# A change to a kernel

A Trainium2 kernel in raw Bass. Each change is traced through the code before it is run; then its result is given, and at the end why.

## The inputs

From the reference program:

~~~python
D_MODEL = 1024
BATCH = 1
SEQ = 1024
DEPTH = 2
CHUNK = 64
N_META = 16
N_A_LAYERS = DEPTH // 2
N_B_LAYERS = DEPTH - N_A_LAYERS
GDN_HEADS = 8
GDN_HEAD_DIM = 128
GDN_WIDTH = GDN_HEADS * GDN_HEAD_DIM
CONV_WIDTH = 4
SB_HEADS = 16
SB_HEAD_DIM = 64
SB_WIDTH = SB_HEADS * SB_HEAD_DIM
SB_BLOCK = 128
D_FF = -(-(8 * D_MODEL) // (3 * 256)) * 256
GDN_IN_COLS = 4 * GDN_WIDTH + 2 * GDN_HEADS
EPS = 1e-6
kernel_name = "yoco_gdn_stickbreaking_hybrid"
_drawn_inputs = setup_inputs
def setup_inputs(seed: int = 0) -> dict:
    key = jax.random.key(seed)
    ks = jax.random.split(key, 20)
    f32 = jnp.float32
    dense = lambda k, shape, fan_in: jax.random.normal(k, shape, f32) * (fan_in ** -0.5)
    gain = lambda k, shape: 1.0 + 0.02 * jax.random.normal(k, shape, f32)
    dt = jnp.exp(jax.random.uniform(ks[5], (N_A_LAYERS, GDN_HEADS), f32, math.log(1e-3), math.log(1e-1)))
    return {
        "x": jax.random.normal(ks[0], (BATCH, SEQ, D_MODEL), f32),
        "meta_tokens": jax.random.normal(ks[1], (N_META, D_MODEL), f32),
        "gdn_norm_g": gain(ks[2], (N_A_LAYERS, D_MODEL)),
        "gdn_w_in": dense(ks[3], (N_A_LAYERS, D_MODEL, GDN_IN_COLS), D_MODEL),
        "gdn_conv_w": dense(ks[4], (N_A_LAYERS, CONV_WIDTH, 3 * GDN_WIDTH), CONV_WIDTH),
        "gdn_a_log": jnp.log(jax.random.uniform(ks[6], (N_A_LAYERS, GDN_HEADS), f32, 1.0, 16.0)),
        "gdn_dt_bias": dt + jnp.log(-jnp.expm1(-dt)),
        "gdn_onorm_g": gain(ks[7], (N_A_LAYERS, GDN_HEAD_DIM)),
        "gdn_w_out": dense(ks[8], (N_A_LAYERS, GDN_WIDTH, D_MODEL), GDN_WIDTH),
        "kv_norm_g": gain(ks[9], (D_MODEL,)),
        "w_kv": dense(ks[10], (D_MODEL, 2 * SB_WIDTH), D_MODEL),
        "sb_norm_g": gain(ks[11], (N_B_LAYERS, D_MODEL)),
        "sb_w_q": dense(ks[12], (N_B_LAYERS, D_MODEL, SB_WIDTH), D_MODEL),
        "sb_w_o": dense(ks[13], (N_B_LAYERS, SB_WIDTH, D_MODEL), SB_WIDTH),
        "ffn_norm_g": gain(ks[14], (DEPTH, D_MODEL)),
        "ffn_w_gate_up": dense(ks[15], (DEPTH, D_MODEL, 2 * D_FF), D_MODEL),
        "ffn_w_down": dense(ks[16], (DEPTH, D_FF, D_MODEL), D_FF),
        "final_norm_g": gain(ks[17], (D_MODEL,)),
    }
def setup_inputs(seed=0):
    import zlib
    import numpy as np
    out = dict(_drawn_inputs(seed))
    spreads = {}
    factors = {'gdn_onorm_g': 4.438,
     'kv_norm_g': 5.395,
     'sb_norm_g': 8.0,
     'ffn_norm_g': 3.021,
     'final_norm_g': 2.872}
    for name, (base, spread) in spreads.items():
        noise = np.random.default_rng([zlib.crc32(name.encode()), seed]).standard_normal(out[name].shape)
        drawn = base * np.exp(spread * noise) if base else spread * noise
        out[name] = __import__('jax').numpy.asarray(drawn.astype(out[name].dtype))
    for name, factor in factors.items():
        out[name] = (out[name] * factor).astype(out[name].dtype)
    return out
~~~

## The kernel

This version passes the check below. Parts that the changes do not touch are left out, as marked.

~~~python
import concourse.bass as bass
from concourse import mybir
from contextlib import ExitStack
F32 = mybir.dt.float32
F32R = mybir.dt.float32r
BF16 = mybir.dt.bfloat16
ALU = mybir.AluOpType
ACT = mybir.ActivationFunctionType
D = 1024
KT = D // 128
SEQ = 1024
META = 16
# ... lines 13 to 31 left out
FG = FF // 256
FIN0 = 9
class Phase:
    def __init__(self, jobs, ring, chunks, prev, mm_jobs=None):
        self.jobs, self.ring, self.chunks, self.nch = jobs, ring, chunks, len(chunks)
# ... lines 37 to 40 left out
    def used(self, s):
        return len(range(s, self.jobs, self.ring)) if s < self.ring else 0
# ... lines 43 to 67 left out
        j, u = divmod(U, NU)
        for g in range(len(TURNS[UNITS[u][1]])):
            no["P", U, g] = n
            n += 1
        if u in V_SLOT and j < PAIRS - 1:
            no["V", j + 1, V_SLOT[u]] = n
            n += 1
    return no
TURN_NO = turn_numbers()
def last_turn(U):
    return TURN_NO["P", U, len(TURNS[UNITS[U % NU][1]]) - 1]
def z_place(U):
    u = U % NU
    n = META + 128 * (UNITS[u][1] + 1)
    return {7: 232, 4: 184, 3: 1272}.get(UNITS[u][1], 0 if u % 2 == 0 else 1536), n
def z_pieces(U):
    z0, n = z_place(U)
    edges = [0] + [e - z0 for e in range(0, 4096, 512) if z0 < e < z0 + n] + [n]
    return list(zip(edges, edges[1:]))
X_OF = [0, 4, 1, 2, 5, 3, 6]
GP = 2 * FG
DOWN_K = [(0, 4), (4, 4), (8, 3)]
NP = GP + 4 * len(DOWN_K)
RING = (4, 5)
STEPS = [(p, i) for i in (0, 2, 6, 1, 3, 4, 5) for p in range(2)] + [(p, i) for p in range(2, GP) for i in range(7)]
for _p in range(GP, NP, 4):
    STEPS += [(p, i) for i in range(5) for p in (_p, _p + 1)] + [(p, i) for p in (_p, _p + 1) for i in (6, 5)]
    STEPS += [(p, i) for p in (_p + 2, _p + 3) for i in range(7)]
STEP_NO = {s: n for n, s in enumerate(STEPS)}
RAW_DONE = [max(STEP_NO[p, i] for i in range(7) if i != 5) for p in range(NP)]
REFILL_ORDER = [0, 1, 2, 3, 4, 6, 5]
BLOCKS = [(0, 0), (1, 0), (1, 1), (0, 1)]
KEPT = {0: 0, 1: 1, 6: 2, 3: 3, 2: 4, 5: 5, 4: 6}
def adds(p, i):
    if p < 2:
        return {0: [], 2: [((0, 0), (1, 0))], 6: [((0, 1), (1, 0))], 1: [((1, 1), (1, 0)), ((0, 1), (0, 1))],
                3: [((1, 1), (1, 1))], 4: [((1, 0), (1, 1))], 5: [((1, 1), (1, 1)), ((0, 1), (0, 1))]}[i]
    return {0: [], 1: [((0, 1), (1, 0))], 2: [((0, 0), (1, 0))], 3: [((1, 1), (0, 1))], 4: [((1, 0), (1, 1))],
            5: [((1, 1), (1, 1)), ((0, 1), (0, 1))], 6: [((0, 1), (0, 1))]}[i]
ADDS = [(p, i, w, r) for p, i in STEPS for w, r in adds(p, i)]
READ_FROM = [max([e + 1 for e in range(a) if ADDS[e][0] == v[0] and ADDS[e][2] == v[3]], default=0) for a, v in enumerate(ADDS)]
FIRST_ADD = {s: min([a for a, v in enumerate(ADDS) if v[:2] == s], default=None) for s in STEPS}
READ_OUT = [max([a + 1 for a, v in enumerate(ADDS) if STEP_NO[v[:2]] <= n], default=0) for n in range(len(STEPS))]
COMPLETE = {(p, b): max(a + 1 for a, v in enumerate(ADDS) if v[0] == p and v[2] == b) for p in range(NP) for b in BLOCKS}
COMPLETE_STEP = {(p, b): max(STEP_NO[v[:2]] for v in ADDS if v[0] == p and v[2] == b) for p in range(NP) for b in BLOCKS}
GATE_STEP = {k: 8 if k == (0, (0, 0)) else COMPLETE_STEP[k] for k in COMPLETE_STEP if k[0] < GP and k[0] % 2 == 0}
FINISH_AT = {}
for _p in range(0, GP, 2):
    for _n, _b in enumerate(BLOCKS):
        FINISH_AT.setdefault(GATE_STEP[_p, _b] + 3, []).append((_p, _n))
for _p in [p for p in range(NP) if p % 2 or p >= GP]:
    for _n, _b in enumerate(BLOCKS):
        _s = COMPLETE_STEP[_p, _b]
        FINISH_AT.setdefault(max(_s, GATE_STEP[0, _b] + 1) + 3 if _p == 1 else _s + (1 if _n else 2), []).append((_p, _n))
FINISH_AT[GATE_STEP[0, BLOCKS[2]] + 3] = [(0, 3), (1, 3)]
FINISH_AT[GATE_STEP[0, BLOCKS[2]] + 4] = [(0, 2), (1, 2)]
# ... lines 124 to 133 stand in the diff
TILE_ORDER = [0, 1, 2, 3, 4, 5, 7, 6]
def finished(g, n):
    return 4 * g + (n if g else (0, 1, 3, 2)[n]) + 1
def rated(g, n):
    return finished(g, n) - (1 if g else 0)
def tiles_of(p):
    return 4 if p < GP else DOWN_K[(p - GP) // 4][1]
def operand_of_step(n):
    p, i = STEPS[n]
    return ((p - GP) // 4, i) if p >= GP and (p - GP) % 4 == 0 else None
def ahead(n, ring):
    new = [n + ring - 1] if n > 1 else [5] if ring == 5 else []
    return [w for w in new if w < len(STEPS)]
def second_tiles(m, l):
    if m.layer:
        return [l - 4] if l >= 4 else []
    return {5: [0], 6: [1], 7: [2, 3]}.get(l, [])
Y_AT = {len(STEPS) - 5: [0, 1], len(STEPS) - 3: [2, 3], len(STEPS) - 2: [4, 5]}
REFILL_AT = {STEP_NO[GP + 4 * c, 0] + (-3, -1, 1, 2, 4, 5, 7)[o]: (c, i) for c in range(len(DOWN_K)) for o, i in enumerate(REFILL_ORDER)}
def trunk(nc, x, meta_tokens, gdn_norm_g, gdn_w_in, gdn_conv_w, gdn_a_log, gdn_dt_bias, gdn_onorm_g,
          gdn_w_out, kv_norm_g, w_kv, sb_norm_g, sb_w_q, sb_w_o, ffn_norm_g, ffn_w_gate_up,
          ffn_w_down, final_norm_g, out):
    ds = bass.ds
    s_in = nc.dram_tensor("s_in", (NC, 128, 32 * C), F32).ap()
    s_kh = nc.dram_tensor("s_kh", (8, 128, L), F32).ap()
    s_kl = nc.dram_tensor("s_kl", (8, 128, L), F32).ap()
    s_dv = nc.dram_tensor("s_dv", (8, 128, L), F32).ap()
    s_g = nc.dram_tensor("s_g", (NC, 8, C), F32).ap()
    s_r = nc.dram_tensor("s_r", (NC, 16, C), F32).ap()
    s_a = [nc.dram_tensor(f"s_a{i}", (FG, 7, 128, n // 2), F32).ap() for i, n in ((0, L), (1, SEQ))]
    s_qh = nc.dram_tensor("s_qh", (8, 128, SEQ), F32).ap()
    s_ql = nc.dram_tensor("s_ql", (8, 128, SEQ), F32).ap()
    s_in_w = s_in.rearrange("c p (t j) -> t p c j", t=32)
    w_in = gdn_w_in[0].rearrange("(k p) n -> p k n", p=128)
    w_go = gdn_w_out[0].rearrange("(k p) n -> p k n", p=128)
    w_kvv = w_kv.rearrange("(k p) n -> p k n", p=128)
    w_q = sb_w_q[0].rearrange("(k p) n -> p k n", p=128)
    w_o = sb_w_o[0].rearrange("(k p) n -> p k n", p=128)
    w_gu = [ffn_w_gate_up[i].rearrange("(k p) n -> p k n", p=128) for i in range(2)]
    w_dn = [ffn_w_down[i].rearrange("(t p) n -> t p n", p=128) for i in range(2)]
    w_dk = [ffn_w_down[i].rearrange("(t p) n -> p t n", p=128) for i in range(2)]
    ctx = ExitStack()
    with ctx:
        def sem(name):
            return ctx.enter_context(nc.semaphore(name))
        def keep(name, shape, dt=F32):
            return ctx.enter_context(nc.sbuf_tensor(name, shape, dt))
        hT = keep("hT", [128, KT, L])
        ident = keep("ident", [128, 128])
        ones = keep("ones", [128, 128])
        pvec = keep("pvec", [128, 121 + 24])
        epsc = keep("epsc", [128, 4])
        CONV, GN, ON, KVN, SBN, FN, FIN = 0, 96, 104, 105, 113, 121, 137
        class Mill:
            def __init__(self, layer):
                self.layer, self.ring = layer, RING[layer]
                self.halves = 2 - layer
# ... lines 191 to 194 left out
            def weight_block(self, p, i):
                kn, raw = tiles_of(p), self.RAW[p % 2]
                half, col = {0: (0, 0), 1: (0, 0), 2: (1, 0), 6: (1, 0), 3: (0, 128), 4: (1, 128), 5: (0, 0)}[i]
                if i == 5:
                    return self.TS[p % 2][:, 0:kn, :]
                if p < GP:
                    return raw[:, 4 * half:4 * half + 4, col:col + 128]
                return raw[:, half:half + 2 * kn - 1:2, col:col + 128]
# ... lines 203 to 234 left out
        for m in mills:
            with ExitStack() as a:
# ... lines 237 to 266 left out
                for s in range(m.ring):
# ... lines 268 to 270 left out
                if m.layer:
# ... lines 272 to 275 left out
                    m.rs.append(ff("rs_h1", [128, m.hn])[:, :])
# ... lines 277 to 499 left out
        def since(ended, n):
            return ended[0], ended[1] + n
# ... lines 502 to 506 left out
        for m in mills:
            (m.f_sum, m.f_hi, m.f_lo, m.f_mm, m.f_t, m.f_d, m.f_s, m.f_g, m.f_r, m.f_a, m.f_x, m.f_h, m.q_a, m.q_b, m.q_c, m.q_lo,
             m.q_t, m.q_p, m.q_g, m.d_hi, m.d_lo, m.st_a, m.st_b, m.st_c, m.st_d, m.f_q) = (next(spare) for _ in range(26))
            m.x_raw = [next(spare) for _ in range(7)]
            m.f_raw = [next(spare) for _ in range(2)]
        def out_free(m, p, b):
# ... lines 513 to 515 left out
            if p <= GP + 1:
# ... lines 517 to 521 left out
        def step_done(p, i):
            return STEP_NO[p, i] + 1
# ... lines 524 to 569 left out
        def _(sp):
# ... lines 571 to 648 left out
            def raw_pair(m, p):
                if p < GP:
                    g, up = divmod(p, 2)
                    c0 = FF * up + 256 * g
                    sp.dma_start(m.RAW[p % 2][:, :, :], w_gu[m.layer][:, :, c0:c0 + 256]).then_inc(m.f_raw[p % 2][0], 16)
                else:
                    c, j = divmod(p - GP, 4)
                    k0, kn = DOWN_K[c]
                    sp.dma_start(m.RAW[p % 2][:, 0:2 * kn, :], w_dk[m.layer][:, 2 * k0:2 * k0 + 2 * kn, 256 * j:256 * j + 256]).then_inc(m.f_raw[p % 2][0], 16)
            def next_raw(m, p):
                sp.wait_ge(*since(m.f_lo, RAW_DONE[p - 2] + 1))
# ... lines 660 to 672 left out
            def refill(m, c, i):
                k0, kn = DOWN_K[c]
                q = X_OF[i]
                sp.wait_ge(*since(m.f_mm, step_done(GP + 4 * c - 1, i)))
                sp.wait_ge(*since({0: m.st_a, 1: m.st_a, 6: m.st_b, 2: m.st_c, 3: m.st_c, 4: m.st_d, 5: m.st_d}[q], 16 * (k0 + kn)))
                sp.dma_start(m.q_full(q, 0, kn), s_a[m.layer][k0:k0 + kn, KEPT[q]].rearrange("g p n -> p g n")).then_inc(m.x_raw[i][0], 16)
            def loads(m):
                for p in range(NP):
                    if p % 2 == 0 and 2 <= p <= GP:
                        keep_rest(m, p // 2 - 1)
                    chunk = (p + 1 - GP) // 4 if p + 1 >= GP and (p + 1 - GP) % 4 == 0 and p + 1 < NP else None
# ... lines 684 to 691 left out
                    if p % 2 and p < GP:
# ... lines 693 to 703 left out
            sp.wait_ge(*since(m.f_mm, step_done(NP - 1, 1)))
# ... lines 705 to 751 left out
            sp.wait_ge(*since(mills[1].f_mm, step_done(NP - 1, 3)))
# ... lines 753 to 761 left out
        def _(pool):
# ... lines 763 to 798 left out
            for i in ON_POOL:
                t0, n, _ = TILES[i]
                pool.wait_ge(y_hi, i + 1)
                pool.tensor_tensor(YL[:, :, t0:t0 + n], hT[:, :, t0:t0 + n], YH[:, :, t0:t0 + n].bitcast(F32),
                                   ALU.subtract).then_inc(y_lp, 1)
# ... lines 804 to 861 left out
                tail, head = 0 <= t, h < NC
                if levels and c:
                    mask(c, 1, 1)
                if levels:
                    decayed(c, 1, 0)
                    mask(c, 4, 0)
                if levels and c:
                    mask(c, 2, 1)
                if levels:
                    decayed(c, 1, 1)
                    mask(c, 5, 0)
                if c == 1:
                    keep_in(LAST)
                if levels and c:
                    mask(c, 3, 1)
                if tail and t < NC - 1:
                    fade(t, 0)
                if levels:
                    mask(c, 4, 1)
                    mask(c, 5, 1)
                    mask(c, 6, 0)
                    mask(c, 6, 1)
                if tail and t < NC - 1:
                    fade(t, 1)
                if head:
                    first_mask(h, 1)
                if head and h:
                    decayed(h, 0, 0)
                if head:
                    mask(h, 1, 0)
                    first_mask(h, 0)
                if c == -1:
                    mask(0, 1, 1)
                    for k in (2, 3):
                        for g in range(2):
                            mask(0, k, g)
                    pool.wait_ge(mm_chunk, P_GO.mm0)
                    for g in range(2):
                        pool.memset(MB[g][:, :], 0.0).then_inc(c_s0, 1)
                    decayed(0, 0, 0)
                if head and h:
                    mask(h, 2, 0)
                    mask(h, 3, 0)
                if head:
                    decayed(h, 0, 1)
                if c == -1:
                    for g in range(2):
                        pool.memset(S[g][:, :], 0.0).then_inc(c_s0, 1)
                        pool.memset(X5[g][0:64, :], 0.0).then_inc(c_s0, 1)
            t0, n = ALL_CH[1]
            for g in range(2):
                pool.wait_ge(x_hi, 3 + g)
                pool.tensor_tensor(XL[:, HG * g:HG * g + HG, t0:t0 + n], onx[:, HG * g:HG * g + HG, t0:t0 + n],
                                   XH[:, HG * g:HG * g + HG, t0:t0 + n].bitcast(F32), ALU.subtract).then_inc(x_lp, 1)
            def mill(m):
                def weight_sum(p, i):
# ... lines 918 to 925 stand in the diff
                        out, a, b, op = a21, a21, a11, ALU.subtract
                    elif i == 1:
                        pool.wait_ge(*since(m.f_sum, SUM_NO[p, 3] + 1))
                        pool.wait_ge(*since(m.f_lo, step_done(p, 0)))
# ... lines 930 to 936 stand in the diff
                    g, b = p // 2, BLOCKS[n]
                    pool.wait_ge(*since(m.f_g, 4 * g + n + 1))
                    pool.tensor_tensor(m.out_block(p, b), m.out_block(p, b), m.factor(b[1]), ALU.mult).then_inc(m.f_r[0], 1)
                def activated(p, n):
                    g, b = p // 2, BLOCKS[n]
                    pool.wait_ge(*since(m.f_d, COMPLETE[p, b]))
                    pool.wait_ge(*(since(m.f_q, 1) if (p, n) == (1, 2) else since(m.f_r, rated(g, n))))
                    pool.tensor_tensor(m.out_block(p, b), m.out_block(p, b), m.out_block(p - 1, b), ALU.mult).then_inc(m.f_a[0], 1)
                def into_stream(p, n):
                    b = BLOCKS[n]
                    c, j = divmod(p - GP, 4)
                    pool.wait_ge(*since(m.f_d, COMPLETE[p, b]))
                    if c:
                        pool.wait_ge(*since(m.f_h, INTO_NO[p - 4, n] + 1))
                    dst = m.half_stream(2 * j + b[0], b[1])
                    pool.tensor_tensor(dst, dst, m.out_block(p, b), ALU.add).then_inc(m.f_h[0], 1)
                ph = m.before
                for l in range(8):
                    if l:
                        for ch, (t0, n) in enumerate(ph.chunks):
                            pool.wait_ge(sq_r, SQ0[ph] + ph.nch * l + ch + 1)
                            pool.tensor_tensor(m.sums[ch], m.sums[ch], m.square[:, 0:n], ALU.add).then_inc(acc_r, 1)
                    if l < 4:
                        pool.wait_ge(taken, m.ready(l))
                        pool.tensor_tensor(m.q_full(3, l, 1)[:, 0, :], m.half_stream(l, 1), m.half_stream(l, 0), ALU.subtract).then_inc(m.q_p[0], 1)
                    for p, i in {3: [(0, 5), (0, 3)], 4: [(1, 5), (1, 3)], 5: [(0, 1)], 6: [(1, 1)]}.get(l, []):
                        weight_sum(p, i)
# ... lines 964 to 971 stand in the diff
                        elif p % 2:
                            activated(p, b)
                        elif (p, b) != (0, 2):
                            gate_scaled(p, b)
            mill(mills[0])
            def store(l):
                m, b, n = l % 8, l % 2, L if l < 16 else SEQ
                pool.wait_ge(t_lo, l + 1)
                if l // 8 != 1:
                    pool.dma_start((s_kh, None, s_qh)[l // 8][m], partH[b][:, 0:n].bitcast(F32)).then_inc(stored[b], 16)
                    pool.dma_start((s_kl, None, s_ql)[l // 8][m], partL[b][:, 0:n].bitcast(F32)).then_inc(stored[b], 16)
                else:
                    pool.dma_start(s_dv[m], partL[b][:, :].bitcast(F32)).then_inc(stored[b], 16)
            def unseen(unit):
                n = z_place(unit)[1]
                last = P_of(unit)[:, n - 128:n]
                pool.wait_ge(t_kp, unit + 1)
                pool.affine_select(out=last, in_=last, compare_op=ALU.is_ge, fill=1.0, base=-1,
                                   pattern=[[-1, 128]], channel_multiplier=1).then_inc(t_km, 1)
            for l in range(23):
                if l == 22:
                    unseen(0)
                    unseen(1)
                    pool.memset(PTb[0][:, 1024:1056], 0.0).then_inc(t_zero, 1)
                    unseen(2)
                    unseen(3)
                    pool.wait_ge(mm_chunk, P_O.mm0)
                    pool.memset(PTs[0][:, 512:544], 0.0).then_inc(t_zero, 1)
                    pool.memset(PTb[1][:, 1024:1056], 0.0).then_inc(t_zero, 1)
                    pool.memset(PTs[1][:, 512:544], 0.0).then_inc(t_zero, 1)
                store(l)
                if l == 19:
                    pool.memset(dV0[:, 0:8, 64:192], 0.0).then_inc(t_zero, 1)
                    pool.memset(dV0[:, 8, :], 0.0).then_inc(t_zero, 1)
            for unit, d in zip((4, 5), dV12):
                unseen(unit)
                pool.memset(d[:, 0:8, 64:192], 0.0).then_inc(t_zero, 1)
                pool.memset(d[:, 8, :], 0.0).then_inc(t_zero, 1)
            store(23)
            for unit in range(6, PAIRS * NU):
                unseen(unit)
            mill(mills[1])
        @block.scalar
        def _(act):
            def hi(s, count):
                act.wait_ge(raw_in[s], count)
                act.activation(WH[s][:, :], raw[s][:, :], ACT.Copy).then_inc(w_hi, 1)
            def hi_scaled(s, count):
                act.wait_ge(w_gain, count)
                act.activation(WH[s][:, :], raw[s][:, :], ACT.Copy).then_inc(w_hi, 1)
            def rsqrt(dst, sums, i):
                act.wait_ge(ss_r, i + 1)
                act.activation(dst, sums, ACT.Ln, bias=epsc[:, 0:1], scale=1.0 / D).then_inc(ssln, 1)
                act.wait_ge(ssln, i + 1)
                act.activation(dst, dst, ACT.Exp, scale=-0.5).then_inc(r_r, 1)
            act.dma_start(prow[0:96, :], gdn_conv_w[0].rearrange("w (t p) -> (w t) p", p=128)).then_inc(p_in, 16)
# ... lines 1028 to 1232 left out
            def stream_high(t):
                m, p = mills[0], GP + 8 + t // 2
                act.wait_ge(*since(m.f_h, INTO_NO[p, 2 if t % 2 else 3] + 1))
                if t < 2:
                    act.wait_ge(*since(m.f_mm, step_done(NP - 1, 0)))
                elif t < 4:
                    act.wait_ge(*since(m.f_lo, len(STEPS)))
                elif t < 6:
                    act.wait_ge(*since(m.f_mm, step_done(NP - 1, 2)))
# ... lines 1242 to 1244 left out
            def mill(m):
                ph = m.before
                def block_high(n):
                    p, i = STEPS[n]
                    kn = tiles_of(p)
                    if i in (0, 2, 4):
                        act.wait_ge(*since(m.f_raw[p % 2], 16 * (p // 2 + 1)))
                    else:
                        act.wait_ge(*since(m.f_sum, SUM_NO[p, i] + 1))
                    if n >= m.ring:
                        act.wait_ge(*since(m.f_mm, n - m.ring + 1))
                    act.activation(m.RH[n % m.ring][:, 0:kn, :], m.weight_block(p, i), ACT.Copy).then_inc(m.f_hi[0], 1)
                def first_sum(p):
                    act.wait_ge(*since(m.f_mm, step_done(p, 0)))
# ... lines 1259 to 1307 left out
                for n in range(1, len(STEPS) + 1):
                    if n in REFILL_AT:
                        refill_high(*REFILL_AT[n])
                    for w in ahead(n, m.ring):
# ... lines 1312 to 1325 left out
                    if i == 0 and p > 1 and p != GP + 1:
                        first_sum(p)
                    if n - 1 == STEP_NO[GP + 1, 0] + 1:
                        first_sum(GP + 1)
                    if n > 1:
                        for p in range(0, GP, 2):
# ... lines 1332 to 1418 left out
            for unit in range(PAIRS * NU):
# ... lines 1420 to 1447 left out
                elif u == 4:
                    pair_result(j - 1)
                elif u in (5, 7):
# ... lines 1451 to 1470 left out
        def _(dve):
            def lo(s, count):
                dve.wait_ge(w_hi, count)
                dve.tensor_tensor(WL[s][:, :], raw[s][:, :], WH[s][:, :].bitcast(F32), ALU.subtract).then_inc(w_lo, 1)
# ... lines 1475 to 1478 left out
            def low(i):
                t0, n, _ = TILES[i]
                dve.wait_ge(y_hi, i + 1)
                dve.tensor_tensor(YL[:, :, t0:t0 + n], hT[:, :, t0:t0 + n], YH[:, :, t0:t0 + n].bitcast(F32),
                                  ALU.subtract).then_inc(y_lo, 1)
# ... lines 1484 to 1505 left out
            dve.tensor_tensor(pick[:, :], ident[:, 0:16], ident[:, 32:48], ALU.add).then_inc(p_cp, 1)
            dve.wait_ge(p_cp, 3)
            dve.tensor_tensor(pick[:, :], pick[:, :], ident[:, 64:80], ALU.add).then_inc(p_cp, 1)
# ... lines 1509 to 1512 left out
            dve.tensor_tensor(pick[:, :], pick[:, :], ident[:, 96:112], ALU.add).then_inc(p_cp, 1)
# ... lines 1514 to 1528 left out
            def in_job(j):
# ... lines 1530 to 1533 left out
                elif j:
# ... lines 1535 to 1541 left out
                if s < 3:
# ... lines 1543 to 1546 left out
                    for i in range(4):
# ... lines 1548 to 1550 left out
                        else:
                            dve.wait_ge(conv, 4 * j + i)
                            y = dve.scalar_tensor_tensor(cac[:, :], cin[:, i:i + L], w, cac[:, :], ALU.mult, ALU.add)
# ... lines 1554 to 1558 left out
            def first_differences(h, g):
# ... lines 1560 to 1563 left out
                for i in range(HG):
                    y = dve.scalar_tensor_tensor(dec[g][:, i * C:(i + 1) * C], gBc[0:C, HG * g + i, :],
                                                 sm[:, h, HG * g + i:HG * g + i + 1], negm[:, :], ALU.subtract, ALU.add)
# ... lines 1567 to 1589 left out
            dve.tensor_tensor(t80[0][:, :, :], a3, dtb[:, :].unsqueeze(1).broadcast_to([C, NC, 8]), ALU.add).then_inc(sml, 1)
# ... lines 1591 to 1596 left out
            dve.tensor_tensor(t80[0][:, :, :], t80[0][:, :, :], t80[1][:, :, :], ALU.add).then_inc(sml, 1)
            dve.tensor_scalar(t80[2][:, :, :], t80[2][:, :, :], 1.0, None, ALU.add).then_inc(sml, 1)
# ... lines 1599 to 1622 left out
            def differences(h, g):
                if h:
                    first_differences(h, g)
                dve.tensor_tensor(kdx[g][:, :].unsqueeze(2), gBc[0:C, HG * g:HG * g + HG, C - 1:C],
                                  sm[:, h, HG * g:HG * g + HG].unsqueeze(2), ALU.subtract).then_inc(cs["dm"][g], 1)
# ... lines 1628 to 1650 left out
            def first_m(h, g):
# ... lines 1652 to 1655 left out
                dve.tensor_tensor(split(by_head(MB[g][:, :])[:, :, 0:52], 0), lower(ps3, 0),
                                  lower(ident[0:C, 0:C], 0).unsqueeze(1).broadcast_to([C, HG, 26, 2]), ALU.add).then_inc(cs["mh"][g], 1)
                dve.tensor_tensor(by_head(M[g][:, :]), ps3,
                                  ident[0:C, 0:C].unsqueeze(1).broadcast_to([C, HG, C]), ALU.add).then_inc(cs["u"][g], 1)
            def add_u(c, v, g):
                dve.wait_ge(cs["xu"][g], 6 * c + v + 1)
                if v < 5:
                    dst = upper(by_head(M[g][:, :]), v)
                    y = split(by_head(PS[0:C, 2 * g + 1, 0:4 * WIDTH[v]]), v)
                    if v < 3:
# ... lines 1666 to 1668 left out
                        dve.tensor_tensor(new, y[:, :, 1:2 * n:2, :], old, ALU.add).then_inc(cs["mh"][g], 1)
                        dve.wait_ge(cs["mh"][g], 4 * c + v + 2)
                    dve.tensor_tensor(dst, y, dst, ALU.add).then_inc(cs["u"][g], 1)
                else:
                    dst = by_head(U[c % 2][g][0:64, :])[:, :, 64:C]
                    dve.tensor_tensor(dst, by_head(PS[0:64, 2 * g, 0:160]), dst, ALU.add).then_inc(cs["uf"][g], 1)
            def residue(t, g):
# ... lines 1676 to 1679 left out
                dve.tensor_tensor(Ru[g][:, :], V[t % 2][g][:, :], PS[0:C, 4 + g, :], ALU.subtract).then_inc(cs["r"][g], 1)
# ... lines 1681 to 1685 left out
            def state(t, g):
                dve.wait_ge(cs["sp"][g], t + 1)
                dve.wait_ge(cs["sm2"][g], t + 1)
                dve.tensor_tensor(S[g][:, :], PS[:, 6 + g, :], S[g][:, :], ALU.add).then_inc(cs["snew"][g], 1)
# ... lines 1690 to 1697 left out
            def go_add(l, ch):
# ... lines 1699 to 1701 left out
                dve.tensor_tensor(hT[:, l, t0:t0 + n], PS[:, GO_BANK[i], 0:n], hT[:, l, t0:t0 + n], ALU.add).then_inc(taken, 1)
            def low(ch, g):
                t0, n = ALL_CH[ch]
                dve.wait_ge(x_hi, 2 * ch + g + 1)
                dve.tensor_tensor(XL[:, HG * g:HG * g + HG, t0:t0 + n], onx[:, HG * g:HG * g + HG, t0:t0 + n],
                                  XH[:, HG * g:HG * g + HG, t0:t0 + n].bitcast(F32), ALU.subtract).then_inc(x_lo, 1)
# ... lines 1708 to 1747 left out
                if c == NC - 1:
                    low(0, 0)
                    low(0, 1)
                if head:
                    scores(h, 1)
                if levels:
                    add_u(c, 4, 1)
                    add_u(c, 4, 0)
                if c == -1:
                    last_taken(0)
                if c == NC - 1:
                    lo(0, P_GO.job0 + 1)
                if levels:
                    residue(c, 0)
                if c == NC:
                    lo(2, P_GO.job0 + 3)
                    lo(3, P_GO.job0 + 4)
                    for l in range(2):
                        go_add(l, 0)
                if c == -1:
                    last_taken(1)
                if head:
                    keys(h, 0)
                if c == -1:
                    last_taken(2)
                if c == NC - 1:
                    lo(1, P_GO.job0 + 2)
                if tail:
                    gated(t, 1)
                if head:
                    first_m(h, 0)
                if levels:
                    add_u(c, 5, 0)
                    add_u(c, 5, 1)
                if head:
                    first_m(h, 1)
            gated(NC - 1, 0)
            low(2, 0)
            low(2, 1)
            def stream_low(t):
                dve.wait_ge(y_hi, Y0[P_KV] + TILE_ORDER.index(t) + 1)
                dve.tensor_tensor(y_low(t), hT[:, t, :], y_high(t).bitcast(F32), ALU.subtract).then_inc(y_lo, 1)
            def mill(m):
                ph = m.before
                def block_low(n):
                    p, i = STEPS[n]
                    kn = tiles_of(p)
                    dve.wait_ge(*since(m.f_hi, n + 1))
                    dve.tensor_tensor(m.RL[n % m.ring][:, 0:kn, :], m.weight_block(p, i), m.RH[n % m.ring][:, 0:kn, :].bitcast(F32),
                                      ALU.subtract).then_inc(m.f_lo[0], 1)
                def gained_low(q, k, t, h, high, count):
                    dve.wait_ge(*since(high, count))
                    dve.scalar_tensor_tensor(m.q_low(q, k, 1)[:, 0, :], m.half_stream(t, h), m.gain_of(t),
                                             m.q_high(q, k, 1)[:, 0, :].bitcast(F32), ALU.mult, ALU.subtract).then_inc(m.q_lo[0], 1)
                def gained_less(q, k, t, h, less, done):
                    dve.scalar_tensor_tensor(m.q_full(q, k, 1)[:, 0, :], m.half_stream(t, h), m.gain_of(t),
                                             m.q_full(less, k, 1)[:, 0, :], ALU.mult, ALU.subtract).then_inc(done[0], 1)
# ... lines 1805 to 1810 stand in the diff
                    for j, (w, r) in enumerate(adds(p, i)):
                        a = FIRST_ADD[p, i] + j
                        if j == 0:
                            dve.wait_ge(*since(m.f_mm, n + 1))
                        if READ_FROM[a]:
                            dve.wait_ge(*since(m.f_d, READ_FROM[a]))
                        elif r == (1, 0):
                            dve.wait_ge(*since(m.f_t, p + 1))
                        if not any(ADDS[e][0] == p and ADDS[e][2] == w for e in range(a)):
                            for free in out_free(m, p, w):
                                dve.wait_ge(*free)
                        dve.tensor_tensor(m.parts(m.out_block(p, w)), z, m.parts(m.out_block(p, r)), ALU.add).then_inc(m.f_d[0], 1)
                def scaled(p, n):
                    b = BLOCKS[n]
                    dve.wait_ge(*since(m.f_d, COMPLETE[p, b]))
                    if p == 0:
                        dve.wait_ge(r_r, R0[ph] + b[1] + 1)
                    dve.tensor_tensor(m.out_block(p, b), m.out_block(p, b), m.factor(b[1]), ALU.mult).then_inc(m.f_s[0], 1)
                def last_rated():
                    b = BLOCKS[2]
                    dve.wait_ge(*since(m.f_g, 3))
                    dve.tensor_tensor(m.out_block(0, b), m.out_block(0, b), m.factor(b[1]), ALU.mult).then_inc(m.f_q[0], 1)
                def down_operands(g):
                    p = 2 * g + 1
                    b11, b12, b21, b22 = (m.out_block(p, b) for b in ((0, 0), (0, 1), (1, 0), (1, 1)))
                    dve.wait_ge(*since(m.f_a, 4 * g + 4))
                    dve.tensor_tensor(m.out_block(p - 1, (1, 1)), b12, b22, ALU.subtract).then_inc(m.f_x[0], 1)
                    dve.tensor_tensor(m.out_block(p - 1, (0, 0)), b12, b11, ALU.subtract).then_inc(m.f_x[0], 1)
                    dve.wait_ge(*since(m.f_x, 4 * g + 2))
                    dve.wait_ge(*since(m.st_b, 16 * (g + 1)))
                    dve.tensor_tensor(b22, b22, m.out_block(p - 1, (0, 0)), ALU.subtract).then_inc(m.f_x[0], 1)
                    dve.wait_ge(*since(m.f_x, 4 * g + 3))
                    dve.wait_ge(*since(m.st_a, 16 * (g + 1)))
                    dve.tensor_tensor(b11, b21, b22, ALU.subtract).then_inc(m.f_x[0], 1)
                def refill_low(c, i):
                    kn = DOWN_K[c][1]
                    dve.wait_ge(*since(m.d_hi, 7 * c + REFILL_ORDER.index(i) + 1))
                    dve.tensor_tensor(m.q_low(X_OF[i], 0, kn), m.q_full(X_OF[i], 0, kn), m.q_high(X_OF[i], 0, kn).bitcast(F32),
                                      ALU.subtract).then_inc(m.d_lo[0], 1)
                def residual(l, ch):
                    t0, n = ph.chunks[ch]
                    place = PLACE[ph][l, ch]
                    dve.wait_ge(mm_chunk, ph.mm0 + place + 1)
                    bank = 2 * (l % 2) + ch if m.layer else GO_BANK[place]
                    dst = hT[:, l, t0:t0 + n]
                    dve.tensor_tensor(dst, PS[:, bank, 0:n], dst, ALU.add).then_inc(taken, 1)
                if m.layer:
                    for s in (2, 3):
                        lo(s, ph.job0 + s + 1)
                else:
                    for l, ch in GO_ORDER[2:10]:
                        residual(l, ch)
                for l in range(8):
                    for ch in range(ph.nch):
                        if m.layer or PLACE[ph][l, ch] >= 10:
                            residual(l, ch)
                    if 0 < l < 5:
                        lo((l - 1) % 4, ph.job0 + l + 4)
                    for k in second_tiles(m, l):
                        dve.wait_ge(taken, m.ready(k + 4))
                        dve.wait_ge(*since(m.q_g, k + 1))
                        gained_less(4, k, k + 4, 1, 3, m.q_t)
                    gained_low(l // 4, l % 4, l, 0, m.q_a, l + 1)
                    if l >= 4:
                        block_low(l - 4)
                dve.wait_ge(*since(m.q_t, 4))
                for k in range(2):
                    gained_less(5, k, 4 + k, 0, 4, m.q_t)
                block_low(4)
                for k in range(4):
                    gained_low(6, k, 4 + k, 1, m.q_c, k + 1)
                for n in range(1, len(STEPS) + 1):
                    if n == STEP_NO[GP, 0] + 2:
                        for w in ahead(n, m.ring):
                            block_low(w)
                        down_operands(GP // 2 - 1)
                    if n in REFILL_AT:
                        refill_low(*REFILL_AT[n])
                    if m.layer == 0 and n in (2, 3):
                        evict(n)
                    if n == 4:
                        for k in range(2, 4):
                            gained_less(5, k, 4 + k, 0, 4, m.q_t)
                        dve.wait_ge(mm_chunk, ph.mm0 + ph.mm)
                        for k in range(4):
                            gained_less(2, k, k, 0, 4, m.q_p)
                        dve.wait_ge(*since(m.q_p, 8))
                        dve.wait_ge(*since(m.q_t, 8))
                        whole_low(4, m.q_b, 4)
                    if n != STEP_NO[GP, 0] + 2:
                        for w in ahead(n, m.ring):
                            block_low(w)
                    if m.layer or n not in (3, 4):
                        evict(n - 1)
                    for p in range(0, GP, 2):
# ... lines 1906 to 1911 stand in the diff
                    if i == (1 if p == 2 else 0) and p % 2 == 0 and 2 <= p < GP:
                        down_operands(p // 2 - 1)
                    if n == 6:
                        whole_low(2, m.q_c, 5)
                    if n == 8:
                        whole_low(5, m.q_c, 6)
                    if n == 9:
                        whole_low(3, m.q_c, 7)
                    if m.layer == 0 and n == len(STEPS) - 3:
                        gain(6, KVN, 16 * (P_KV.slot0[0] + 1))
                    if m.layer == 0 and n == len(STEPS) - 2:
                        lo(6, P_KV.job0 + 1)
                    if m.layer == 0 and n in Y_AT:
                        for t in Y_AT[n]:
                            stream_low(t)
            def result(t):
                z = PS[:, :, :].rearrange("p b n -> p (b n)")[:, 512 * OUT_BANK[t]:512 * OUT_BANK[t] + D]
                if t == 0:
                    dve.wait_ge(c_dt, 48)
                dve.wait_ge(r_r, R_END + t // 2 + 1)
                dve.scalar_tensor_tensor(fo1[:, t, :], z, fsq1[:, t:t + 1], mills[1].final_gain, ALU.mult, ALU.mult).then_inc(x_cpv, 1)
            def squares(ch):
                n, b, a = ALL_CH[ch][1], ch % 2, ACC0[P_KV] + 3 * ch
                dve.wait_ge(sq_r, SQ0[P_KV] + ch + 1)
                for i, w in enumerate((4, 2, 1)):
                    dve.wait_ge(acc_r, a + i)
                    dve.tensor_tensor(sqb[:, b, 0:w, 0:n], sqb[:, b, 0:w, 0:n], sqb[:, b, w:2 * w, 0:n], ALU.add).then_inc(acc_r, 1)
            def scan(U):
                n = z_place(U)[1]
                dve.wait_ge(t_km, U + 1)
                P = P_of(U)[:, 0:n][:, ::-1]
                dve.tensor_tensor_scan(P, P, P, 1.0, ALU.mult, ALU.bypass).then_inc(t_p, 1)
            def low_part(l):
                m, b, n = l % 8, l % 2, L if l < 16 else SEQ
                x = obuf[:, b, 0:n]
                if l > 1:
                    dve.wait_ge(stored[b], stored_by(l - 2))
                if l // 8 == 1:
                    dve.wait_ge(taken, TAKEN0[P_KV] + 3 * (l + 1))
                    d = partL[b][:, :].bitcast(F32)
                    dve.tensor_tensor(d[:, 1:L], x[:, 0:L - 1], x[:, 1:L], ALU.subtract)
                    dve.tensor_scalar(d[:, 0:1], x[:, 0:1], -1.0, None, ALU.mult)
                    dve.tensor_copy(bias[:, m, 0, :], x[:, 0:SEQ].rearrange("p (i q) -> p i q", q=128)[:, :, 127])
                    dve.tensor_copy(bias[:, m, 1, :], x[:, META:L].rearrange("p (i q) -> p i q", q=128)[:, :, 127]).then_inc(t_lo, 1)
                else:
                    dve.wait_ge(t_hi, l + 1 if l < 8 else l - 7)
                    dve.tensor_tensor(partL[b][:, 0:n], x, partH[b][:, 0:n].bitcast(F32), ALU.subtract).then_inc(t_lo, 1)
            def project():
                gain(7, KVN, 16 * (P_KV.slot0[1] + 1))
                stream_low(7)
                stream_low(6)
                lo(7, P_KV.job0 + 2)
                squares(0)
                gain(8, KVN, 16 * (P_KV.slot0[2] + 1))
                lo(8, P_KV.job0 + 3)
                squares(1)
# ... lines 1968 to 1998 left out
            def outputs(j, ch):
# ... lines 2000 to 2004 left out
                for w, (q0, q1) in enumerate(((0, 96), (96, 128))):
                    v = bias[:, j, w, 4 * ch:4 * ch + 4].unsqueeze(2).broadcast_to([128, 4, q1 - q0])
                    dve.tensor_tensor(dst[:, :, q0:q1], src[:, :, q0:q1], v, ALU.add).then_inc(t_ot, 1)
            def pair_result(j):
                dve.wait_ge(t_oh, j + 1)
                dve.tensor_tensor(XL[:, j, META:L], oT[:, :], XH[:, j, META:L].bitcast(F32), ALU.subtract).then_inc(t_ol, 1)
# ... lines 2011 to 2021 left out
            for ch in (1, 0):
# ... lines 2023 to 2025 left out
                dve.tensor_tensor(XL[:, PAIRS - 1, cols], oT[:, 512 * ch:512 * ch + 512], XH[:, PAIRS - 1, cols].bitcast(F32),
                                  ALU.subtract).then_inc(t_ol, 1)
# ... lines 2028 to 2031 left out
        def _(pe):
# ... lines 2033 to 2201 left out
            def level_t(c, v, g):
                if v < 4:
# ... lines 2204 to 2206 left out
                    elif c:
# ... lines 2208 to 2285 left out
            def go_chunk(l, ch):
# ... lines 2287 to 2291 left out
                elif l == 0:
                    pe.wait_ge(x_lo, 2 + ch)
                for g in range(2):
                    if i < 2:
                        pe.wait_ge(cs["snew"][g], NC - 1)
                    elif i == 2:
                        pe.wait_ge(cs["uf"][g], NC)
                    elif i == 8:
# ... lines 2300 to 2404 left out
            def mill(m):
                ph = m.before
                def product(n):
                    p, i = STEPS[n]
                    q, kn, acc, cols = X_OF[i], tiles_of(p), m.acc(n), m.hn // m.halves
                    pe.wait_ge(*since(m.f_lo, n + 1))
# ... lines 2411 to 2415 left out
                    for k in range(kn):
                        if p == 0 and i in (0, 2, 6):
                            pe.wait_ge(*since(m.q_lo, {0: 0, 2: 4, 6: 8}[i] + k + 1))
                        elif p == 0 and k == 0:
                            pe.wait_ge(*since(m.q_lo, {1: 13, 3: 14, 4: 15, 5: 16}[i]))
                        wh, wl = m.RH[n % m.ring][:, k, :], m.RL[n % m.ring][:, k, :]
# ... lines 2422 to 2431 left out
                def acc_free(n):
                    taken0 = TAKEN0[ph]
                    if m.layer:
                        return [drained(n - 8)] if n >= 8 else {2: [(taken, taken0 + 16)], 6: [(ssln, R0[ph] + 2)]}.get(n, [])
# ... lines 2436 to 2532 left out
            def project():
# ... lines 2534 to 2545 left out
                for l in range(P_KV.jobs + P_Q.jobs):
# ... lines 2547 to 2571 left out
                    for ch, (t0, n) in enumerate(ph.chunks):
# ... lines 2573 to 2579 left out
                        elif m >= 2:
# ... lines 2581 to 2593 left out
            def final(t):
# ... lines 2595 to 2599 left out
                else:
                    pe.wait_ge(*since(m1.f_h, 4 * (NP - GP)))
# ... lines 2602 to 2626 left out
def kernel(**inputs):
# ... lines 2628 to 2633 left out
    for name in _INS:
        a = _np.ascontiguousarray(inputs[name])
        arrays[f"in_{name}"] = a
        args.append(nc.dram_tensor(f"in_{name}", a.shape, _mybir.dt.from_np(a.dtype), kind="ExternalInput").ap())
# ... lines 2638 to 2641 left out
~~~

## The check

Each version is built for the chip and then run in the instruction-level simulator with its race detector on. The run must end, and the outputs must be finite and agree with the reference within bounds. A version can fail by a data race, a semaphore race, a deadlock, NaN or inf, wrong values, a read of memory that it has not written, or a refusal by the build. The simulator fills memory that was never written with NaN and refuses most reads of bytes that still belong to an earlier tile.

## Change 1, to the kernel above

~~~diff
--- before.py
+++ after.py
@@ -124,10 +124,9 @@
 SUM_AT = {}
 for _p in range(2, NP):
     _n = STEP_NO[_p, 0]
-    _turn = (_p - GP) % 4 if _p >= GP else 3
-    for _i, _back in (((5, 6), (3, 6), (1, 4), (6, -5)), ((5, 3), (3, 3), (1, 3), (6, -5)), ((5, 5), (3, 5), (1, 5), (6, 1)),
-                      ((5, 4), (3, 4), (1, 4), (6, 1)) if _p == 2 else ((5, 3), (3, 3), (1, 3), (6, 2)) if _p == 3 else ((5, 6), (3, 6), (1, 4), (6, 2)))[_turn]:
-        SUM_AT.setdefault(_n - _back, []).append((_p, _i))
+    _beside = _p >= GP and (_p - GP) % 4 < 2
+    for _i, _after in ((5, -3), (3, -3), (1, -3), (6, 4 if _beside else 1)):
+        SUM_AT.setdefault(_n + _after, []).append((_p, _i))
 SUM_NO = {s: n for n, s in enumerate([(0, 5), (0, 3), (1, 5), (1, 3), (0, 1), (1, 1), (0, 6), (1, 6)]
                                      + [s for n in sorted(SUM_AT) for s in SUM_AT[n]])}
 INTO_NO = {s: n for n, s in enumerate([s for n in sorted(FINISH_AT) for s in FINISH_AT[n] if s[0] >= GP])}
@@ -918,8 +917,6 @@
                     a11, a21 = m.weight_block(p, 0), m.weight_block(p, 3)
                     if i == 5:
                         pool.wait_ge(*since(m.f_raw[p % 2], 16 * (p // 2 + 1)))
-                        if p > 1:
-                            pool.wait_ge(*since(m.f_lo, step_done(p - 2, 5)))
                         out, a, b, op = m.weight_block(p, 5), a21, m.weight_block(p, 4), ALU.add
                     elif i == 3:
                         pool.wait_ge(*since(m.f_sum, SUM_NO[p, 5] + 1))
@@ -930,7 +927,7 @@
                         out, a, b, op = a11, m.weight_block(p, 5), a11, ALU.subtract
                     else:
                         pool.wait_ge(*since(m.f_sum, SUM_NO[p, 1] + 1))
-                        pool.wait_ge(*since(m.f_lo, step_done(p, 3 if p >= GP and (p - GP) % 4 < 2 else 2)))
+                        pool.wait_ge(*since(m.f_lo, step_done(p, 2)))
                         out, a, b, op = m.weight_block(p, 6), m.weight_block(p, 2), a11, ALU.subtract
                     pool.tensor_tensor(out, a, b, op).then_inc(m.f_sum[0], 1)
                 def gate_scaled(p, n):
@@ -964,8 +961,6 @@
                 weight_sum(0, 6)
                 weight_sum(1, 6)
                 for n in range(4, len(STEPS) + 4):
-                    for p, i in SUM_AT.get(n, []):
-                        weight_sum(p, i)
                     for p, b in FINISH_AT.get(n, []):
                         if p >= GP:
                             into_stream(p, b)
@@ -1805,6 +1800,22 @@
                 def whole_low(q, high, count):
                     dve.wait_ge(*since(high, count))
                     dve.tensor_tensor(m.q_low(q, 0, 4), m.q_full(q, 0, 4), m.q_high(q, 0, 4).bitcast(F32), ALU.subtract).then_inc(m.q_lo[0], 1)
+                def weight_sum(p, i):
+                    a11, a21 = m.weight_block(p, 0), m.weight_block(p, 3)
+                    dve.wait_ge(*since(m.f_sum, SUM_NO[p, i]))
+                    if i == 5:
+                        dve.wait_ge(*since(m.f_raw[p % 2], 16 * (p // 2 + 1)))
+                        dve.wait_ge(*since(m.f_lo, step_done(p - 2, 5)))
+                        out, a, b, op = m.weight_block(p, 5), a21, m.weight_block(p, 4), ALU.add
+                    elif i == 3:
+                        out, a, b, op = a21, a21, a11, ALU.subtract
+                    elif i == 1:
+                        dve.wait_ge(*since(m.f_lo, step_done(p, 0)))
+                        out, a, b, op = a11, m.weight_block(p, 5), a11, ALU.subtract
+                    else:
+                        dve.wait_ge(*since(m.f_lo, step_done(p, 2)))
+                        out, a, b, op = m.weight_block(p, 6), m.weight_block(p, 2), a11, ALU.subtract
+                    dve.tensor_tensor(out, a, b, op).then_inc(m.f_sum[0], 1)
                 def evict(n):
                     p, i = STEPS[n]
                     z = m.acc(n)
@@ -1906,6 +1917,8 @@
                         for b in range(4):
                             if GATE_STEP[p, BLOCKS[b]] == n - 1:
                                 scaled(p, b)
+                    for w in SUM_AT.get(n, []):
+                        weight_sum(*w)
                     p, i = STEPS[n - 1]
                     if n == GATE_STEP[0, BLOCKS[2]] + 3:
                         last_rated()
~~~

### Trace

1. The hunks, in order.
 - `SUM_AT`: sums 5, 3 and 1 of pass p are now listed at `_n - 3`, sum 6 at `_n + 1`, or `_n + 4` for the interleaved passes (`_beside`). `SUM_NO` is derived from it.
 - Pool `weight_sum`, i == 5: the `f_lo` wait guarded by `p > 1` goes (TS).
 - Pool `weight_sum`, i == 6: the wait becomes `step_done(p, 2)` always.
 - Pool loop: the `SUM_AT` calls go; Pool keeps the eight sums of passes 0 and 1.
 - Vector: a new `weight_sum` with RAW, TS, `f_sum`, `f_raw`, `f_lo`.
 - Vector loop: the `SUM_AT` calls are placed after the `scaled` loop and before `p, i = STEPS[n - 1]`.

2. Constants. D_FF is 2816, so FG = 11, GP = 22, NP = 34. Steps 0 to 13 are passes 0 and 1. `STEP_NO[p, 0]` is 14 + 7(p − 2) up to p = 21, so 14 for p = 2 and 147 for p = 21. Then p = 22 is at 154, 23 at 155, 24 at 168, 25 at 175, 26 at 182, 27 at 183; the last, p = 33, is at 231. There are 238 steps. The first key of `SUM_AT` is 11 and the largest is 232, both inside `range(1, len(STEPS) + 1)`, so every sum is issued.

3. Does `f_sum` now have two incrementing engines that can mix? The Pool sums (0,5), (0,3), (1,5), (1,3), (0,1), (1,1), (0,6), (1,6) hold numbers 0 to 7. The first Vector sum, (2,5), waits `f_sum >= SUM_NO[2, 5]` = 8. It therefore follows all eight Pool increments. Each later Vector sum waits for its predecessor's number, so the count has one ordered history. No semaphore race there.

4. Are the in-place overwrites still guarded? Sum 5 writes TS[p % 2]; its earlier readers are block 5 of p − 2, covered by `step_done(p - 2, 5)`, and sum 1 of p − 2, covered by the serial `f_sum` wait. Sum 3 overwrites a21 after sum 5 read it, again by that wait. Sum 1 overwrites a11 after `step_done(p, 0)`, which also implies the high copy was made, since `block_low` waits for `f_hi`. Sum 6 overwrites block 2 after `step_done(p, 2)`. For p = 22 the older wait was on block 3, but the bytes overwritten are half 1, column 0, which block 3 (half 0, column 128) does not use. That closes the weaker wait. All operands are SBUF fp32 tiles on the Vector engine, which may read and write SBUF.

5. Is the raw weight there when sum 5 runs? It waits `16 * (p // 2 + 1)` on `f_raw[p % 2]`. `next_raw` reloads after `f_lo` reaches `RAW_DONE[p - 2] + 1`; block 6 or a later block of p − 2 is in that maximum, so its sums have finished. For p = 24, RAW_DONE[22] = 164, and on layer 0 `block_low(164)` is issued at n = 161, before sum 5 at n = 165.

6. A new concern comes with the engine change: Vector now both produces the sums and, through `block_low`, waits on their consumers. The chain is: `block_low(w)` waits `f_hi >= w + 1`; the Scalar engine's `block_high(w)` for i not in (0, 2, 4) waits `f_sum >= SUM_NO[p, i] + 1`. So each sum must be issued by Vector before the `block_low` of its block. The Trainium skill's PSUM page says the VectorE queue is strict FIFO, so a waiting instruction holds what is behind it.

7. Layer 0, `RING[0] = 4`: `ahead(n, 4)` gives w = n + 3. With N = `STEP_NO[p, 0]`, the block (p, 1) at step N + 1 has its `block_low` at n = N − 2. Sum 1 is issued at n = N − 3. For p = 2: sums at n = 11, `block_low(15)` at n = 12. The sum's own wait, `step_done(2, 0)` = 15, is met by `block_low(14)` at n = 11, placed earlier in that trip. TS waits `step_done(0, 5)` = 13, also met.

8. Layer 0, interleaved passes. (22,1) is step 156, with `block_low` at 153 and sum at 151; (23,1) is step 157, with `block_low` at 154 and sum at 152, whose wait `step_done(23, 0)` = 156 is met by `block_low(155)` at n = 152. (22,6) is 164, `block_low` at 161, sum at 158; (23,6) is 166, `block_low` at 163, sum at 159, waiting for step 159, done at n = 156. Ordinary sum 6 at N + 1 precedes `block_low(N + 6)` at N + 3. p = 27: sum 5 at n = 180 waits `step_done(25, 5)` = 181, given by `block_low(180)` at n = 177. Layer 0 shows no cycle.

9. Layer 1, `RING[1] = 5`: `ahead(n, 5)` is [5] at n = 1 and n + 4 after that. `block_low` of step N + 1 now falls at n = N − 3, the very trip in which sums 5, 3 and 1 are listed. Which comes first inside the trip? The lines `for w in ahead(n, m.ring): block_low(w)` stand before `evict(n - 1)` and the `scaled` loop; the added `for w in SUM_AT.get(n, []): weight_sum(*w)` stands after it. So `block_low` is first.

10. Real numbers for p = 2 on layer 1. Step 14 is (2, 0) and step 15 is (2, 1). At n = 10, `block_low(14)` is issued. At n = 11, `block_low(15)` runs `dve.wait_ge(*since(m.f_hi, 16))`. The sixteenth `f_hi` increment is `block_high(15)`; its i is 1, so it takes the branch `act.wait_ge(*since(m.f_sum, SUM_NO[p, i] + 1))`. `SUM_AT[11]` is [(2,5), (2,3), (2,1)], numbers 8, 9 and 10, so the wait is for 11.

11. Can anything else lift `f_sum` to 11? Pool in `mill(mills[1])` makes only eight sums, since its loop call was removed. The other three come from Vector, after `block_low(15)` in program order. Scalar waits for Vector's sum, and Vector waits for Scalar's copy: a cycle independent of timing. The 277–499 and 502–506 parts left out do not hold an issue of these sums, since `weight_sum` on Vector is defined inside `mill` and its printed loop is the caller. The exception at `STEP_NO[GP, 0] + 2` = 156 does not touch n = 11.

12. Would the old placement have stalled too? The old list put sum 1 of p = 2 at N − 4 on Pool, an engine that `block_low` does not block. The cycle is therefore new.

13. Ranking. No race, bad operand or missing load was found, and layer 0 works through its counts. On layer 1 the Vector engine stops at `block_low(15)` in trip 11 with `f_hi` at 15, and Scalar stops at `block_high(15)` with `f_sum` at 8. This is met on every schedule, before any output of layer 1, so the forecast is a deadlock.

Verdict before the run: it deadlocks (chance of passing: 3 in 100).

### Result

The version deadlocked.

~~~text
DeadlockException: Deadlock detected!
simulate(): machine quiescent with 7 timeline(s) still parked — deadlock:
  Core 0: ACT waits for DVE, DVE waits for ACT.
  Core 0: ACT is stuck at I-7095 (EventSemaphore, just before kernel.py:1251): c_uf1 (Sem187) is 18 and must be >= 21. DVE I-12869 (TensorTensor, kernel.py:1818) would add 1, but comes 6 instructions after I-12859, where DVE is stuck; 127 more instructions would add to it.
  Core 0: DVE is stuck at I-12859 (TensorTensor, kernel.py:1791): c_x0 (Sem158) is 75 and must be >= 76. ACT I-7096 (Activation, kernel.py:1251) would add 1, but comes 1 instruction after I-7095, where ACT is stuck; 222 more instructions would add to it.
  Core 0: PL is stuck at I-2711 (TensorTensor, kernel.py:936): c_u0 (Sem200) is 61 and must be >= 62. ACT I-7101 (Activation, kernel.py:1259) would add 1, but comes 4 instructions after I-7095, where ACT is stuck; 42 more instructions would add to it.
  Core 0: PE is stuck at I-31880 (EventSemaphore, just before kernel.py:2438): c_x1 (Sem159) is 75 and must be >= 76. DVE I-12859 (TensorTensor, kernel.py:1791) would add 1, but DVE is stuck at it; 222 more instructions would add to it.
  Core 0: SP is stuck at I-728 (DMACopy, kernel.py:664): c_lt0 (Sem214) is 61 and must be >= 62. PL I-2714 (TensorTensor, kernel.py:941) would add 1, but comes 2 instructions after I-2711, where PL is stuck; 42 more instructions would add to it.
~~~

## Trying a fix

Steps 9 to 11 found it: DVE at 1791 needs c_x0 (`f_hi`) 76 and holds 75; ACT at 1251 needs c_uf1 (`f_sum`) 21 and holds 18. Layer 1 must list each sum one trip earlier; layer 0 must not, since its `block_low(14)` runs at n = 11.

~~~diff
--- before.py
+++ after.py
@@ -1918,5 +1918,5 @@
                             if GATE_STEP[p, BLOCKS[b]] == n - 1:
                                 scaled(p, b)
-                    for w in SUM_AT.get(n, []):
+                    for w in SUM_AT.get(n + m.layer, []):
                         weight_sum(*w)
                     p, i = STEPS[n - 1]
~~~

On layer 1 sums 5, 3 and 1 fall at N − 4, after `block_low(N)` of that trip and before `block_low(N + 1)`; sum 6 falls before its block too. The `f_lo` and `f_raw` counts they wait for are already reached there, also for passes 22 to 33. Keys 11 to 232 become trips 10 to 231, so no sum is lost and `SUM_NO` stays valid. A second fault in the unreached part of layer 1 remains the risk, a small one. Chance of passing: 90 in 100.

The patched version passed the check.

The run confirms that both layers now pass the check; the patched version was not run on a chip. The patch cures the fault: it adds no wait, and all sums after pass 1 stay on Vector. It gives up only the listed trip on layer 1, where each sum is issued one trip earlier. The sentence before the run that the `f_lo` and `f_raw` counts are already reached holds for `f_lo`, whose increments stand earlier in Vector's queue, but says too much for `f_raw`: a load on SP raises that count, and Vector may still have to wait for it. Part of the lines that issue the loads is left out, so that these waits end rests on the run that passed. Another place to mend would be a call before `for w in ahead(n, m.ring):` on layer 1 alone (not run).

## Why change 1 failed

The rule comes from the code: on Vector, a sum must be issued before any `block_low` that needs its result through Scalar. A place that satisfies this for `RING[0] = 4` need not satisfy it for `RING[1] = 5`, where `ahead` runs one step further. Before the change, Pool issued these sums outside Vector's queue, so a waiting `block_low` could not hold them back by queue order; of the `f_lo` counts, they waited only for those of earlier blocks. A chip would hang too (not run): the waits are circular and the Trainium skill's PSUM page calls VectorE's queue strict FIFO.

The trace in hindsight. The forecast was right, and by the real cause. Step 9 decided it, by placing `block_low` before the added loop in the same trip, and step 10 gave the exact pair of waits. Step 11 spoke for left-out parts when it said they hold no issue of these sums; the result supports it, since the next `f_sum` increment named is a Vector instruction behind the stuck one. Step 8's finding for layer 0 agrees with the stop at layer 1's trip 11, and the patched version, which leaves layer 0's order as it was, passed.

To carry over. When producer work moves onto an engine that also waits for a consumer of its result, compare the trip and the position within the trip at which each is issued, for every ring depth the shared loop serves.
